# Weight look-ahead during the last V projection (`v_last`, the `ws` operand queue and its `whi`/`wlo` slots)

A Trainium2 kernel in Tile, reviewed for correctness before it was run.

## The reference

~~~python
import math
import jax
import jax.numpy as jnp
from jax import lax
import numpy as np
D_MODEL = 1024
BATCH = 1
SEQ = 512
DEPTH = 1
DEC_BATCH = 1
DEC_SEQ = 256
PAST_LEN = 128
N_META = 16
NORM_EPS = 1e-6
SSM_WIDTH = D_MODEL // 2
SSM_GROUP = 16
SSM_GROUPS = SSM_WIDTH // SSM_GROUP
SSM_STATE = 64
SSM_DT_MIN = 1e-3
SSM_DT_MAX = 1e-1
RET_HEADS = 4
RET_QK_DIM = 128
RET_V_DIM = 2 * RET_QK_DIM
RET_QK_WIDTH = RET_HEADS * RET_QK_DIM
RET_V_WIDTH = RET_HEADS * RET_V_DIM
RET_CHUNK = 128
ROPE_BASE = 10000.0
D_FF = ((-(-8 * D_MODEL // 3) + 255) // 256) * 256
IN_SPLITS = (SSM_WIDTH, RET_QK_WIDTH, RET_QK_WIDTH, RET_V_WIDTH, RET_V_WIDTH, D_MODEL, D_MODEL)
IN_WIDTH = sum(IN_SPLITS)
IN_SPLIT_POINTS = tuple(sum(IN_SPLITS[:i + 1]) for i in range(len(IN_SPLITS) - 1))
kernel_name = "hybrid_s5_retention_encoder"
def _rmsnorm(x, g):
    xf = x.astype(jnp.float32)
    return xf * lax.rsqrt(jnp.mean(xf * xf, axis=-1, keepdims=True) + NORM_EPS) * g.astype(jnp.float32)
def _rope(x, pos):
    half = x.shape[-1] // 2
    inv = ROPE_BASE ** (-jnp.arange(half, dtype=jnp.float32) / half)
    ang = pos[:, None] * inv[None, :]
    cos = jnp.cos(ang)[None, :, None, :]
    sin = jnp.sin(ang)[None, :, None, :]
    x1, x2 = x[..., :half], x[..., half:]
    return jnp.concatenate([x1 * cos - x2 * sin, x1 * sin + x2 * cos], axis=-1)
def _cplx_scan_combine(e1, e2):
    a1r, a1i, b1r, b1i = e1
    a2r, a2i, b2r, b2i = e2
    return (a1r * a2r - a1i * a2i,
            a1r * a2i + a1i * a2r,
            a2r * b1r - a2i * b1i + b2r,
            a2r * b1i + a2i * b1r + b2i)
def _s5_branch(u, lam_re, lam_im, log_step, b_re, b_im, c_re, c_im, d_skip):
    f32 = jnp.float32
    bsz, seq_len, _ = u.shape
    ug = u.astype(f32).reshape(bsz, seq_len, SSM_GROUPS, SSM_GROUP)
    y = ug * d_skip.astype(f32).reshape(SSM_GROUPS, SSM_GROUP)
    a_shape = (1, seq_len, SSM_GROUPS, SSM_STATE)
    for direction in range(2):
        lr = lam_re[direction].astype(f32)
        li = lam_im[direction].astype(f32)
        dt = jnp.exp(log_step[direction].astype(f32))[:, None]
        mag = jnp.exp(lr * dt)
        ab_re = mag * jnp.cos(li * dt)
        ab_im = mag * jnp.sin(li * dt)
        den = lr * lr + li * li
        nr = ab_re - 1.0
        coef_re = (nr * lr + ab_im * li) / den
        coef_im = (ab_im * lr - nr * li) / den
        br = b_re[direction].astype(f32)
        bi = b_im[direction].astype(f32)
        bb_re = coef_re[..., None] * br - coef_im[..., None] * bi
        bb_im = coef_re[..., None] * bi + coef_im[..., None] * br
        bu_re = jnp.einsum('blgh,gph->blgp', ug, bb_re)
        bu_im = jnp.einsum('blgh,gph->blgp', ug, bb_im)
        a_re = jnp.broadcast_to(ab_re, a_shape)
        a_im = jnp.broadcast_to(ab_im, a_shape)
        _, _, s_re, s_im = lax.associative_scan(
            _cplx_scan_combine, (a_re, a_im, bu_re, bu_im), reverse=(direction == 1), axis=1)
        y = (y + jnp.einsum('blgp,ghp->blgh', s_re, c_re[direction].astype(f32))
             - jnp.einsum('blgp,ghp->blgh', s_im, c_im[direction].astype(f32)))
    return y.reshape(bsz, seq_len, SSM_WIDTH)
def _decay_matrix(log_gf, log_gb, n):
    i = jnp.arange(n)[:, None]
    j = jnp.arange(n)[None, :]
    df = jnp.maximum(i - j, 0).astype(jnp.float32)
    db = jnp.maximum(j - i, 0).astype(jnp.float32)
    return jnp.where(i >= j,
                     jnp.exp(log_gf[:, None, None] * df),
                     jnp.exp(log_gb[:, None, None] * db))
def _retention(q, k, v, log_gf, log_gb):
    bsz, seq_len = q.shape[:2]
    C = RET_CHUNK
    n_chunks = (seq_len - N_META) // C
    qm, km, vm = q[:, :N_META], k[:, :N_META], v[:, :N_META]
    def chunked(t):
        return t[:, N_META:].reshape(bsz, n_chunks, C, RET_HEADS, t.shape[-1])
    qr, kr, vr = chunked(q), chunked(k), chunked(v)
    s_real = jnp.einsum('bnchd,bnshd->bnhcs', qr, kr) * _decay_matrix(log_gf, log_gb, C)
    o_real = jnp.einsum('bnhcs,bnshe->bnche', s_real, vr)
    s_meta = jnp.einsum('bchd,bshd->bhcs', qm, km) * _decay_matrix(log_gf, log_gb, N_META)
    o_meta = jnp.einsum('bhcs,bshe->bche', s_meta, vm)
    pos_c = jnp.arange(C, dtype=jnp.float32)[:, None]
    pos_m = jnp.arange(N_META, dtype=jnp.float32)[:, None]
    xs = (jnp.moveaxis(qr, 1, 0), jnp.moveaxis(kr, 1, 0), jnp.moveaxis(vr, 1, 0))
    wq_f = jnp.exp(log_gf * (pos_c + 1.0))
    wk_f = jnp.exp(log_gf * (C - 1.0 - pos_c))
    carry_f = jnp.exp(log_gf * C)[None, :, None, None]
    state0 = jnp.einsum('bshd,bshe,sh->bhde', km, vm, jnp.exp(log_gf * (N_META - 1.0 - pos_m)))
    def fwd_step(state, chunk):
        qn, kn, vn = chunk
        out = jnp.einsum('bchd,bhde,ch->bche', qn, state, wq_f)
        state = carry_f * state + jnp.einsum('bshd,bshe,sh->bhde', kn, vn, wk_f)
        return state, out
    _, o_fwd = lax.scan(fwd_step, state0, xs)
    wq_b = jnp.exp(log_gb * (C - pos_c))
    wk_b = jnp.exp(log_gb * pos_c)
    carry_b = jnp.exp(log_gb * C)[None, :, None, None]
    def bwd_step(state, chunk):
        qn, kn, vn = chunk
        out = jnp.einsum('bchd,bhde,ch->bche', qn, state, wq_b)
        state = jnp.einsum('bshd,bshe,sh->bhde', kn, vn, wk_b) + carry_b * state
        return state, out
    state_meta, o_bwd = lax.scan(bwd_step, jnp.zeros_like(state0), xs, reverse=True)
    o_meta = o_meta + jnp.einsum('bchd,bhde,ch->bche', qm, state_meta,
                                 jnp.exp(log_gb * (N_META - pos_m)))
    o_real = o_real + jnp.moveaxis(o_fwd + o_bwd, 0, 1)
    return jnp.concatenate(
        [o_meta, o_real.reshape(bsz, n_chunks * C, RET_HEADS, RET_V_DIM)], axis=1)
def _encoder(x, meta_tokens, norm_mix_g, w_in, ssm_lam_re, ssm_lam_im, ssm_log_step,
             ssm_b_re, ssm_b_im, ssm_c_re, ssm_c_im, ssm_d, w_ssm_glu, ret_decay_logit,
             w_ret_out, w_out, norm_ffn_g, w_ffn_in, w_ffn_out, norm_final_g):
    f32 = jnp.float32
    bsz, seq, _ = x.shape
    seq_len = N_META + seq
    h = jnp.concatenate(
        [jnp.broadcast_to(meta_tokens.astype(f32)[None], (bsz, N_META, D_MODEL)), x.astype(f32)], axis=1)
    pos = jnp.arange(seq_len, dtype=f32)
    for layer in range(DEPTH):
        n1 = _rmsnorm(h, norm_mix_g[layer])
        proj = n1 @ w_in[layer].astype(f32)
        u, q, k, v, g_ret, gate_a, gate_b = jnp.split(proj, IN_SPLIT_POINTS, axis=-1)
        y_ssm = jax.nn.gelu(_s5_branch(u, ssm_lam_re[layer], ssm_lam_im[layer], ssm_log_step[layer],
                                       ssm_b_re[layer], ssm_b_im[layer], ssm_c_re[layer],
                                       ssm_c_im[layer], ssm_d[layer]))
        a_val, a_gate = jnp.split(y_ssm @ w_ssm_glu[layer].astype(f32), 2, axis=-1)
        branch_a = a_val * jax.nn.sigmoid(a_gate)
        q = _rope(q.reshape(bsz, seq_len, RET_HEADS, RET_QK_DIM), pos) * (RET_QK_DIM ** -0.5)
        k = _rope(k.reshape(bsz, seq_len, RET_HEADS, RET_QK_DIM), pos)
        v = v.reshape(bsz, seq_len, RET_HEADS, RET_V_DIM)
        log_g = jax.nn.log_sigmoid(ret_decay_logit[layer].astype(f32))
        o = _retention(q, k, v, log_g[0], log_g[1])
        o = o * lax.rsqrt(jnp.mean(o * o, axis=-1, keepdims=True) + NORM_EPS)
        o = o.reshape(bsz, seq_len, RET_V_WIDTH) * jax.nn.silu(g_ret)
        branch_b = o @ w_ret_out[layer].astype(f32)
        mixed = jax.nn.sigmoid(gate_a) * branch_a + jax.nn.sigmoid(gate_b) * branch_b
        h = h + mixed @ w_out[layer].astype(f32)
        n2 = _rmsnorm(h, norm_ffn_g[layer])
        ff_gate, ff_up = jnp.split(n2 @ w_ffn_in[layer].astype(f32), 2, axis=-1)
        h = h + (jax.nn.silu(ff_gate) * ff_up) @ w_ffn_out[layer].astype(f32)
    out = _rmsnorm(h, norm_final_g)
    return out[:, N_META:].astype(x.dtype)
def setup_inputs(seed: int = 0) -> dict:
    key = jax.random.key(seed)
    ks = jax.random.split(key, 24)
    f32 = jnp.float32
    def normal(k, shape):
        return jax.random.normal(k, shape, f32)
    def dense(k, fan_in, fan_out):
        return normal(k, (DEPTH, fan_in, fan_out)) * fan_in ** -0.5
    def gain(k, shape):
        return 1.0 + 0.02 * normal(k, shape)
    ssm_shape = (DEPTH, 2, SSM_GROUPS, SSM_STATE)
    b_shape = (DEPTH, 2, SSM_GROUPS, SSM_STATE, SSM_GROUP)
    c_shape = (DEPTH, 2, SSM_GROUPS, SSM_GROUP, SSM_STATE)
    n_idx = jnp.arange(SSM_STATE, dtype=f32)
    heads = jnp.arange(RET_HEADS, dtype=f32)
    decay_init = jnp.log(2.0 ** (5.0 + heads) - 1.0)
    return {
        "x_prompt": normal(ks[0], (BATCH, SEQ, D_MODEL)),
        "x_sample": normal(ks[1], (DEC_BATCH, DEC_SEQ, D_MODEL)),
        "meta_tokens": 0.5 * normal(ks[2], (N_META, D_MODEL)),
        "norm_mix_g": gain(ks[3], (DEPTH, D_MODEL)),
        "w_in": dense(ks[4], D_MODEL, IN_WIDTH),
        "ssm_lam_re": -0.5 + 0.01 * normal(ks[5], ssm_shape),
        "ssm_lam_im": jnp.pi * n_idx + 0.01 * normal(ks[6], ssm_shape),
        "ssm_log_step": jax.random.uniform(ks[7], (DEPTH, 2, SSM_GROUPS), f32,
                                           math.log(SSM_DT_MIN), math.log(SSM_DT_MAX)),
        "ssm_b_re": normal(ks[8], b_shape) * (2 * SSM_GROUP) ** -0.5,
        "ssm_b_im": normal(ks[9], b_shape) * (2 * SSM_GROUP) ** -0.5,
        "ssm_c_re": 0.5 * normal(ks[10], c_shape),
        "ssm_c_im": 0.5 * normal(ks[11], c_shape),
        "ssm_d": normal(ks[12], (DEPTH, SSM_WIDTH)),
        "w_ssm_glu": dense(ks[13], SSM_WIDTH, 2 * D_MODEL),
        "ret_decay_logit": decay_init + 0.01 * normal(ks[14], (DEPTH, 2, RET_HEADS)),
        "w_ret_out": dense(ks[15], RET_V_WIDTH, D_MODEL),
        "w_out": dense(ks[16], D_MODEL, D_MODEL),
        "norm_ffn_g": gain(ks[17], (DEPTH, D_MODEL)),
        "w_ffn_in": dense(ks[18], D_MODEL, 2 * D_FF),
        "w_ffn_out": dense(ks[19], D_FF, D_MODEL),
        "norm_final_g": gain(ks[20], (D_MODEL,)),
    }
def reference(x_prompt, x_sample, meta_tokens, norm_mix_g, w_in, ssm_lam_re, ssm_lam_im,
              ssm_log_step, ssm_b_re, ssm_b_im, ssm_c_re, ssm_c_im, ssm_d, w_ssm_glu,
              ret_decay_logit, w_ret_out, w_out, norm_ffn_g, w_ffn_in, w_ffn_out, norm_final_g):
    params = (meta_tokens, norm_mix_g, w_in, ssm_lam_re, ssm_lam_im, ssm_log_step,
              ssm_b_re, ssm_b_im, ssm_c_re, ssm_c_im, ssm_d, w_ssm_glu, ret_decay_logit,
              w_ret_out, w_out, norm_ffn_g, w_ffn_in, w_ffn_out, norm_final_g)
    y_prompt = _encoder(x_prompt, *params)
    y_sample = _encoder(x_sample, *params)
    return (y_prompt, y_sample)
_drawn_inputs = setup_inputs
def setup_inputs(seed=0):
    import zlib
    import numpy as np
    out = dict(_drawn_inputs(seed))
    spreads = {}
    factors = {'norm_mix_g': 3.965, 'ssm_lam_re': 8.0, 'norm_ffn_g': 4.087, 'norm_final_g': 2.958}
    for name, (base, spread) in spreads.items():
        noise = np.random.default_rng([zlib.crc32(name.encode()), seed]).standard_normal(out[name].shape)
        drawn = base * np.exp(spread * noise) if base else spread * noise
        out[name] = jnp.asarray(drawn.astype(out[name].dtype))
    for name, factor in factors.items():
        out[name] = (out[name] * factor).astype(out[name].dtype)
    return out
~~~

## The kernel before

This version deadlocked:

~~~text
DeadlockException: Deadlock detected!
Tile bank_3392 (needed by I-3419, InstMatmult from kernel.py::76) is waiting for a slot of tag 'bank' (without tag= or offset=, a tile's tag is its name) of pool 'pb' (bufs=6); all of that tag's slots are held by bank_3191, bank_3192, bank_3307, bank_3308, bank_3390, bank_3391.
Tile whi_3253 (needed by I-3254, InstActivation from kernel.py::87) is waiting for a slot of tag 'whi' (without tag= or offset=, a tile's tag is its name) of pool 'wk' (bufs=6); all of that tag's slots are held by whi_2893, whi_2897, whi_3195, whi_3199, whi_3243, whi_3248.
If the tiles on a line above must be live at the same time, raise bufs= for their tag or give some of them another tag.
  line 2191, in kernel: with tile.TileContext(nc) as tc:
~~~

Parts that the change does not touch are left out, as marked.

~~~python
import math
from collections import deque
import concourse.bass as bass
import concourse.tile as tile
from concourse import mybir
from concourse.masks import make_identity
F32 = mybir.dt.float32
F32R = mybir.dt.float32r
I32 = mybir.dt.int32
AF = mybir.ActivationFunctionType
ALU = mybir.AluOpType
PSUM = bass.MemoryType.PSUM
DRAM = bass.MemoryType.DRAM
D = 1024
NM = 16
SP = 512
SS = 256
NT = SP + SS
NA = NT + NM
KT = D // 128
H = 4
DV = 256
G = 32
DFF = 2816
KF = DFF // 128
EPS = 1e-6
MAGIC = 12582912.0
QSCALE = 128 ** -0.5
SPILL = 10
WR = 3
WH = 6
EARLY = (1, 2)
AH = 6
WARM = 24
NPLAIN = 20
NC = 3
PV = ((1, 0, 1, 0), (0, 1, 0, 1))
ZR = (0, 1, 0, 1)
PL = {3: (1, 1, 0, 0), 5: (1, 1, 0, 0), 6: (0, 0, 0, 0)}
PLAN = (2, 1, 1, 1)
GE = ((1, 1, 0, 1), (1, 1, 1, 1), (1, 1, 1, 1), (1, 0, 1, 1))
RS = ((1, 1, 1, 0), (1, 1, 1, 1), (1, 1, 0, 1), (1, 1, 1, 1))
DE = ((1, 1, 1, 1), (1, 1, 0, 1), (1, 1, 1, 1), (1, 1, 0, 1))
VLP = (0, 1, 2)
SEQ = 'B Z0 A D KS VM KM F V0 KL QD F C F F V1 F V2 KT S2 F F KU ST QL KR F F O2 S1 VL F Z2 F QU S0 O1 QR F DL Z1 QS F O0 F ZL'
HALF = 3.84
E_T = (1.9, 0.72)
R_T = (13.5, 0.997)
X_T = (45, 1.361)
S_T = (2.0, 4.8, 7.6, 10.4, 14, 20, 27, 34, 41, 48)
T_FREE = 82.607
C_DT = 2.446
Y_T = (73, 3.91)
N0 = 11
def build(nc, tc, I, O):
    V = nc.vector
    A = nc.scalar
    P = nc.gpsimd
    T = nc.tensor
    def pool(name, bufs=1, side=None, space=None):
# ... lines 61 to 67 left out
        return tc.tile_pool(name=name, bufs=bufs, **kw)
# ... lines 69 to 88 left out
    MUL, ADD, SUB = ALU.mult, ALU.add, ALU.subtract
# ... lines 90 to 98 left out
    uscr = dr.tile([512, 8, 99], F32, name="uscr")
    yscr = dr.tile([512, 8, 97], F32, name="yscr")
    kdscr = dr.tile([G, 16, 15, 16], F32, name="kdscr")
    fbscr = dr.tile([G // 4, 128, 2, 4, 128], F32, name="fbscr")
    kqscr = dr.tile([2 * H, 128, NA], F32, name="kqscr")
    vscr = dr.tile([H, 128, 6, DV], F32, name="vscr")
    vmscr = dr.tile([H, 2 * NM, DV], F32, name="vmscr")
    zscr = dr.tile([H, 128, 6, DV], F32, name="zscr")
    tabscr = dr.tile([H, 128, 6, 256], F32, name="tabscr")
    gascr = dr.tile([KT, 128, NT], F32, name="gascr")
    gbscr = dr.tile([KT, 128, NT], F32, name="gbscr")
# ... lines 110 to 113 left out
    def pair():
        return pp.tile([128, 2, 512], F32, name="pair", tag="pair")
    def single():
        return p1.tile([128, 512], F32, name="single", tag="single")
    cp = enter(pool("cp"))
    ident = cp.tile([128, 128], F32, name="ident")
    make_identity(nc, ident)
    mhalf = cp.tile([128, 8], F32, name="mhalf")
    P.memset(mhalf, -0.5)
    zero8 = cp.tile([128, 8], F32, name="zero8")
# ... lines 124 to 127 left out
    def load(src, p=None):
        if p is None:
            r = wk.tile([128, 1024], F32, name="wraw", tag="wraw", bufs=WR)
        else:
            r = p.tile([128, 1024], F32, name="wrax", tag="wrax")
        nc.sync.dma_start(out=r, in_=src)
        return r
    def convert(x, eng=V, p=wk, bufs=WH, tag="w"):
        hi = p.tile([128, 512], F32R, name="whi", tag=tag + "hi", bufs=bufs)
        lo = p.tile([128, 512], F32R, name="wlo", tag=tag + "lo", bufs=bufs)
# ... lines 138 to 141 left out
    def staged(x):
        hi = wk.tile([128, 512], F32R, name="whi", tag="whi", bufs=WH)
# ... lines 144 to 147 left out
        def rest():
            lo = wk.tile([128, 512], F32R, name="wlo", tag="wlo", bufs=WH)
# ... lines 150 to 167 left out
    class Ops:
        def __init__(self, src, ahead):
            self.src, self.q, self.ahead = src, deque(), ahead
        def fill(self, n):
            while len(self.q) < n:
# ... lines 173 to 176 left out
        def next(self):
            self.fill(1)
            w = self.q.popleft()
            self.fill(self.ahead)
            return w
        def two(self):
# ... lines 183 to 292 left out
    def rstd_of(ss, width, p, n=1, parts=128):
        r = p.tile([128, n], F32, name="rstd", tag="rstd", bufs=4)
        v = p.tile([128, n], F32, name="rvar", tag="rvar", bufs=4)
        y = p.tile([128, n], F32, name="rtmp", tag="rtmp", bufs=4)
# ... lines 297 to 307 left out
    def rstd_from(part, ss, p, n=1):
        r, v, y = (p.tile([128, n], F32, name=m, tag=f"{m}{n}", bufs=3) for m in ("rstd", "rvar", "rtmp"))
# ... lines 310 to 324 left out
        return r
    ws = Ops(weights(), 0)
    n1p_cm = pool("n1p", side="right")
    n1p = enter(n1p_cm)
    n1 = [n1p.tile([128, KT, n], F32R, name=f"n1{s}") for s, n in (("hi", NA + NM), ("lo", NA))]
    sp_cm = pool("sp", side="right")
    sp = enter(sp_cm)
    lgc = cp.tile([128, 8], F32, name="lgc")
    dcols = cp.tile([128, 6, 4], F32, name="dcols")
    carry = cp.tile([128, 4], F32, name="carry")
    wm = cp.tile([16, 4], F32, name="wm")
    dlg = cp.tile([128, 8], F32, name="dlg")
    midx = cp.tile([16, 1], F32, name="midx")
    prm = sp.tile([128, 3, G], F32, name="prm")
    Bb = sp.tile([128, 2, G, 16], F32, name="Bb")
    Cc = sp.tile([128, 2, G, 16], F32, name="Cc")
    pwF = sp.tile([128, 2, 9, G], F32, name="pwF")
    Dg = sp.tile([48, 16, G], F32, name="Dg")
    dcol = sp.tile([48, G], F32, name="dcol")
    eye = sp.tile([48, 16], F32, name="eye")
    nb = [0]
    tp = []
    def tmp(n=G, dt=F32):
        nb[0] += 1
        return tp[-1].tile([128, n], dt, name=f"pt{nb[0]}", tag="pt", bufs=44 if tp[-1] is x0 else 12)
# ... lines 350 to 383 left out
    pw = sp.tile([128, 2, 9, G], F32, name="pw")
    sc = pwE = None
    def s5_params():
# ... lines 387 to 451 left out
        def powers():
            for st, n in ((1, 1), (2, 2), (4, 4)):
                ts_ = [x0.tile([128, 4, G], F32, name="pq", tag="pq", bufs=4)[:, :n] for _ in range(4)]
# ... lines 455 to 464 left out
        bts = [x0.tile([128, G, 16], F32, name="bt", tag="bt", bufs=2) for _ in range(2)]
# ... lines 466 to 514 left out
    gmix = x0.tile([128, D], F32, name="gmix")
    braw = x0.tile([128, 2, G, 16], F32, name="braw")
    xts = [x0.tile([128, D], F32, name="xt", tag="xt", bufs=7) for _ in range(7)]
    nxs = [x0.tile([128, D], F32, name="nx", tag="nx", bufs=7) for _ in range(7)]
# ... lines 519 to 547 left out
    def row_scale(i):
        n = rows[i]
        ss = x0.tile([128, 1], F32, name="ss", tag="ss", bufs=4)
# ... lines 551 to 604 left out
    def u_out(m):
        us = s5.tile([128, 8, 99], F32, name="us", tag="us", bufs=2)
# ... lines 607 to 615 left out
    def decay_params():
        w = [x0.tile([128, 8], F32, name=f"dp{i}") for i in range(4)]
        e, x, y, z = w
        k = x0.tile([128, 8], I32, name="dpk")
# ... lines 620 to 665 left out
    to_features(2)
    uws[0] = ws.two()
    n1_hi(1)
    n1_lo(1)
# ... lines 670 to 673 left out
    scale_row(3)
    uws[1] = ws.two()
    row_scale(4)
    to_features(3)
# ... lines 678 to 680 left out
    scale_row(4)
    uws[2] = ws.two()
    row_scale(5)
    to_features(4)
# ... lines 685 to 697 left out
    u_block(0, 1)
    uws[3] = ws.two()
    step(1000)
    leave(x0_cm)
# ... lines 702 to 705 left out
    Vt = s5.tile([128, G, 99], F32, name="Vt")
    X = s5.tile([128, 2, G, 99], F32, name="X")
    BK = 4
    NB = G // BK
    spare = []
    def gbank(b, pwt, t0, Bm, neg):
        gs = slice(b * BK, (b + 1) * BK)
        er9, ei9 = (s5t.tile([128, BK, 9, 16], F32, name=n, tag=n, bufs=2)
# ... lines 714 to 727 left out
        else:
            tm = tn = s5.tile([128, BK, 8, 16], F32, name="tm", tag="tm", bufs=1)
# ... lines 730 to 737 left out
    def e_lane():
        def transposed(e):
            et = s5.tile([128, 2, BK, 128], F32, name="et", tag="et", bufs=2)
# ... lines 741 to 801 left out
    def table_lane():
        bms = [s5t.tile([128, 2, BK, 48], F32, name=f"bm{i}") for i in range(2)]
# ... lines 804 to 806 left out
        for b in range(NB + 2):
# ... lines 808 to 825 left out
            if 0 < b < NB + 1:
# ... lines 827 to 829 left out
                ks = s5t.tile([48, BK, 9, 16], F32, name="ks", tag="ks", bufs=2)
# ... lines 831 to 841 left out
    GK = 2 * math.sqrt(2 / math.pi)
    def y_lane():
# ... lines 844 to 846 left out
        def load_t(b2):
            tables(2 * b2 + 1)
            tg = s5.tile([128, 2 * BK, 128], F32, name="tg", tag="tg", bufs=2)
# ... lines 850 to 853 left out
        def load_f(b):
            tables(b)
            fb = s5.tile([128, 2, BK, 128], F32, name="fb", tag="et", bufs=2)
            nc.sync.dma_start(out=fb, in_=fbscr[b])
            return fb
        def carried(b):
            gs = slice(b * BK, (b + 1) * BK)
            sy = s5.tile([128, 2, BK, 97], F32, name="sy", tag="us", bufs=2)
# ... lines 862 to 874 left out
        for b in range(NB + 1):
# ... lines 876 to 890 left out
            if b > 0:
                c = b - 1
                psv = pss.pop(c)
                if c % 2 == 0:
                    yss[c // 2] = s5.tile([128, 2 * BK, 97], F32, name="ys", tag="ys", bufs=2)
                ys = yss[c // 2]
                t1 = s5.tile([128, BK, 97], F32, name="gt1", tag="tm", bufs=1)
# ... lines 898 to 911 left out
    def ret_tables():
        def rt(tag):
            return s5.tile([128, 2, 256], F32, name="rt", tag=tag, bufs=2)
# ... lines 915 to 938 left out
    KH = [slice(0, 4), slice(4, 8)]
    TH = [slice(0, 384), slice(384, 768)]
# ... lines 941 to 951 left out
    def sums_lane():
        for c in range(4):
            x, y = (tc_.tile([128, 384], F32, name=n, tag=n) for n in ("sx", "sy"))
# ... lines 955 to 968 left out
    rel = s5.tile([128, 2, 256], F32, name="rel")
    jrow = s5.tile([128, 256], F32, name="jrow")
# ... lines 971 to 982 left out
    def run_event(name):
        nonlocal tn1, tc_
        if name == "free":
# ... lines 986 to 992 left out
            for op in (T4, T3, T2):
                nops[op] = [tn1.tile([128, 4, 384], F32R, name=f"n1t{op}{x}") for x in ("hi", "lo")]
# ... lines 995 to 1001 left out
    def bank():
        banked[0] += 1
        return pb.tile([128, 512], F32, name="bank", tag="bank")
    def small(name, bufs=1):
        return gp.tile([128, 384], F32, name=name, tag=name, bufs=bufs)
# ... lines 1007 to 1009 left out
    def product(op, ops, kt=4, onto=None):
        w = ws.next()
        ps = bank()[:, :384] if onto is None else onto
        for k in range(kt):
# ... lines 1014 to 1054 left out
    def hilo(name, shape, src, eng=V, p=None):
        p = p or hp
        hi = p.tile(shape, F32R, name=name + "hi", tag=name + "hi")
        lo = p.tile(shape, F32R, name=name + "lo", tag=name + "lo")
# ... lines 1059 to 1061 left out
    def tab(h, name, j, bufs=1, p=None):
        t = (p or hp).tile([128, 2, 256], F32, name=name, tag=name, bufs=bufs)
        nc.sync.dma_start(out=t, in_=tabscr[h][:, 2 * j:2 * j + 2])
        return t
    def rotated(i, n):
        x = (hp if i % 2 else ha).tile([128, NA], F32, name="kr", tag="qr" if i % 2 else "kr", bufs=1 + i % 2)
        s = ha.tile([128, NA], F32, name="sw", tag="sw", bufs=1)
# ... lines 1069 to 1097 left out
    def dm_load(h):
        if h < H:
            st[h]["dm"] = tab(h, "dm", 0)
    def q_turn(h):
        if h < H:
            turn(st[h]["qr"], st[h]["qs"])
    def q_rope(h):
        if h < H:
            tt(V, st[h]["qr"], st[h]["qr"], st[h]["qs"], ADD)
    def q_split(h):
        if h < H:
            st[h]["q"] = hilo("qT", [128, NT], st[h]["qr"])
    def q_decay(h):
        qr, wq = st[h]["qr"], st[h]["wq"]
        tt(P, wq[:, 1], qr[:, 0:256], wq[:, 1], MUL)
        qf = qr.rearrange("p (n c) -> p n c", n=3)
        tt(P, qf, qf, wq[:, 0:1].to_broadcast([128, 3, 256]), MUL)
        st[h]["qf"], st[h]["qb"] = qf, wq[:, 1]
    VP = (2, 0, 1)
    def vr():
        return ha.tile([128, 2, DV], F32, name="vr", tag="vr", bufs=2)
    def vm_load(h):
        if h < H:
            st[h]["vmr"] = vr()[:NM]
            nc.sync.dma_start(out=st[h]["vmr"], in_=vmscr[h].rearrange("(i p) c -> p i c", i=2))
    def v_load(h, i):
        if h < H:
            st[h]["vr", i] = vr()
            nc.sync.dma_start(out=st[h]["vr", i], in_=vscr[h][:, 2 * VP[i]:2 * VP[i] + 2])
    def vm_split(h):
        vmr = st[h]["vmr"]
        tt(P, vmr[:, 0], vmr[:, 0], vmr[:, 1], ADD)
        st[h]["vm"] = hilo("vm", [16, DV], vmr[:, 0], p=ha)
        v_load(h, 1)
    def v_split(h, i):
        if i == 0:
            st[h]["v"] = [hp.tile([128, 6, DV], F32R, name=n, tag=n) for n in ("vhi", "vlo")]
        j = 2 * VP[i]
        vhi, vlo = (x[:, j:j + 2] for x in st[h]["v"])
        act(vhi, st[h]["vr", i], AF.Copy)
        tt(P if i in VLP else V, vlo, st[h]["vr", i], raw(vhi), SUB)
        if i == 0:
            v_load(h, 2)
    def k_states(h):
        kwT = st[h]["kwT"]
        ps = bank()
        for j in range(4):
            T.transpose(ps[:, j * 128:(j + 1) * 128], kwT[:, j * 128:(j + 1) * 128], ident)
        st[h]["kw"] = hilo("kw", [128, 512], ps, p=ha)
    def k_meta(h):
        ps = bank()
        T.transpose(ps[:16, :128], st[h]["kr"][:, NT:], ident)
        kmw = ha.tile([16, 128], F32, name="kmw", tag="kmw")
        ts(V, kmw, ps[:16, :128], wm[:, h:h + 1], MUL)
        st[h]["km"] = hilo("km", [16, 128], kmw, p=ha)
    def states(h):
        vhi, vlo = st[h]["v"]
        kw = st[h]["kw"]
        S0 = hp.tile([128, DV], F32, name="S0", tag="S0")
        S1 = hp.tile([128, DV], F32, name="S1", tag="S1")
        Sb = hp.tile([128, DV], F32, name="Sb", tag="Sb")
        pm = bank()
        mm3(pm[:, :256], st[h]["km"], st[h]["vm"], True, True)
        act(S0, pm[:, :256], AF.Copy)
        ps = bank()
        for j in range(2):
            mm3(ps[:, :256], [x[:, j * 128:(j + 1) * 128] for x in kw], [vhi[:, j], vlo[:, j]], j == 0, j == 1)
        for j in range(2, 4):
            mm3(ps[:, 256:], [x[:, j * 128:(j + 1) * 128] for x in kw], [vhi[:, j], vlo[:, j]], j == 2, j == 3)
        stt(S1, S0, carry[:, h:h + 1], ps[:, :256], MUL, ADD)
        act(Sb, ps[:, 256:], AF.Copy)
        st[h]["S"] = (S0, S1, Sb)
    def scores(h, ch):
        khl, qhl, dm = st[h]["k"], st[h]["q"], st[h]["dm"]
        ps = bank()
        for s_ in range(2):
            k0 = 256 * ch + 128 * s_
            mm3(ps[:, s_ * 256:(s_ + 1) * 256], [x[:, k0:k0 + 128] for x in khl],
                [x[:, 256 * ch:256 * ch + 256] for x in qhl], True, True)
        sr = hp.tile([128, 512], F32, name="sr", tag="sr", bufs=1)
        tt(V, sr, ps, dm.rearrange("p a b -> p (a b)"), MUL)
        st[h]["s", ch] = hilo("sT", [128, 512], sr)
    def outs(h, ch):
        vhi, vlo = st[h]["v"]
        S0, S1, Sb = st[h]["S"]
        qf, qb = st[h]["qf"], st[h]["qb"]
        shl = st[h]["s", ch]
        po = bank()
        for ct in range(2):
            o = po[:, ct * 256:(ct + 1) * 256]
            ql = slice(128 * ct, 128 * ct + 128)
            for s_ in range(2):
                mm3(o, [x[:, s_ * 256 + 128 * ct:s_ * 256 + 128 * ct + 128] for x in shl],
                    [vhi[:, 2 * ch + s_], vlo[:, 2 * ch + s_]], s_ == 0, False)
            if ch == 0:
                mm(o, qb[:, ql], Sb, False, False)
            mm(o, qf[:, ch, ql], (S1 if ch == 1 else S0), False, True)
        ss = hp.tile([128, 2], F32, name="ssr", tag="ssr", bufs=3)
        zo = hp.tile([128, 2, DV], F32, name="zo", tag="zo", bufs=1)
        for ct in range(2):
            act(zo[:, ct], po[:, ct * 256:(ct + 1) * 256], AF.Square, accum_out=ss[:, ct:ct + 1])
        st[h]["z", ch] = zo, po, rstd_of(ss, DV, hp, 2)
    def z_out(h, ch):
        zo, po, r = st[h]["z", ch]
        for ct in range(2):
            ts(V, zo[:, ct], po[:, ct * 256:(ct + 1) * 256], r[:, ct:ct + 1], MUL)
        nc.sync.dma_start(out=zscr[h][:, 2 * ch:2 * ch + 2], in_=zo)
    filler = gate_pairs()
    def f(n=1):
        for _ in range(n):
            next(filler, None)
    t1s = {}
    def t1_sum(c, eng):
        x = small(("q1", "u1", "u2")[c]) if c < 3 else hp.tile([128, 512], F32, name="sr", tag="sr", bufs=1)[:, :384]
        b1 = hp.tile([128, 2, DV], F32, name="zo", tag="zo", bufs=1).rearrange("p a b -> p (a b)")[:, :384]
        rsum(x, T1, c, eng)
        rsum(b1, B11, c, eng)
        tt(eng, x, x, b1, SUB)
        t1s[c] = x
    def b_start():
        nonlocal gp, hp, ha, pb
        leave(s5_cm)
        leave(cms["tc"])
        leave(p1_cm)
        leave(pp_cm)
        cms["pb"] = pool("pb", bufs=6, space=PSUM)
        pb = enter(cms["pb"])
        stg.extend(pb.tile([128, 512], F32, name="stg", tag="stg", bufs=2) for _ in range(2))
        cms["gp"] = pool("gp", side="right")
        gp = enter(cms["gp"])
        cms["ha"] = pool("ha", side="right")
        ha = enter(cms["ha"])
        cms["hp"] = pool("hp")
        hp = enter(cms["hp"])
        tabs.extend(ha.tile([128, SP + NM], F32, name=n) for n in ("cosT", "sinT"))
    tabs = []
    def b_steps():
        k_load(0)
        yield
        nc.sync.dma_start(out=tabs[0], in_=I["cosT"])
        nc.sync.dma_start(out=tabs[1], in_=I["sinT"])
        t1_sum(0, P)
        yield
        q_load(0)
        t1_sum(1, V)
        yield
        k_turn(0)
        yield
        vm_load(0)
        v_load(0, 0)
        k_rope(0)
        yield
        q_turn(0)
        t1_sum(2, V)
        yield
        dm_load(0)
        q_rope(0)
        yield
        q_split(0)
        t1_sum(3, V)
        yield
        fetch(NPLAIN + 3)
    def stage():
        return s5.tile([128, NA], F32, name="sgst", tag="sgst", bufs=2)
    def kq_unit(i):
        meta = 0 if i % 2 else NM
        w = ws.two()
        ps = pair()
        s = stage()
        for b in range(2):
            n = 384 + meta * b
            for kh in range(2):
                for k in range(4 * kh, 4 * kh + 4):
                    mm3(ps[:, b, :n], wsl(w, k * 128, 128), [x[:, k, 384 * b:384 * b + n] for x in n1],
                        k == 0, k == KT - 1)
                if kh == 0:
                    yield HALF / 2
            act(s[:, 384 * b:384 * b + n], ps[:, b, :n], AF.Copy, scale=QSCALE if i % 2 else 1.0)
            yield HALF / 2
        nc.sync.dma_start(out=kqscr[i][:, :NT + meta], in_=s[:, :NT + meta])
    def v_unit(h):
        ws.ahead = 2
        w = []
        for g in ((0, 1), (2, 3), (4, 5, 6)):
            pr = pair()
            ps = [pr[:, 0, :DV], pr[:, 1, :DV]] + ([single()[:2 * NM, :DV]] if len(g) > 2 else [])
            for kh in range(2):
                if len(w) < 4:
                    w += ws.two()
                for p, j in zip(ps, g):
                    v_block(p, j, w, kh)
                    yield HALF / 3
            s = stage()
            act(s[:, :512].rearrange("p (j c) -> p j c", j=2), pr[:, :, :DV], AF.Copy)
            nc.sync.dma_start(out=vscr[h][:, g[0]:g[0] + 2], in_=s[:, :512].rearrange("p (j c) -> p j c", j=2))
            if len(g) > 2:
                s = stage()
                act(s[:2 * NM, :DV], ps[2], AF.Copy)
                nc.sync.dma_start(out=vmscr[h], in_=s[:2 * NM, :DV])
    def v_last(h):
        w = []
        pre = b_steps()
        for g in ((0, 1), (2, 3), (4, 5, 6)):
            ps = [bank() for _ in g]
            for kh in range(2):
                if len(w) < 4:
                    w += ws.two()
                for p, j in zip(ps, g):
                    v_block(p[:128 if j < 6 else 2 * NM, :DV], j, w, kh)
                    next(pre, None)
                if len(g) > 2 and kh == 0:
                    ws.fill(3)
            for p, j in zip(ps, g):
                n = 128 if j < 6 else 2 * NM
                s = small("c", NC)[:n, :DV]
                act(s, p[:n, :DV], AF.Copy)
                nc.sync.dma_start(out=vscr[h][:, j] if j < 6 else vmscr[h], in_=s)
        for _ in pre:
            pass
    def plain_units():
        for i in range(2 * H):
            yield from kq_unit(i)
        for h in range(H - 1):
            yield from v_unit(h)
    next(lanes["e"])
    u_out(0)
    u_block(1, 1)
    u_out(1)
    u_block(2, 1)
    u_out(2)
    u_block(3, 0)
    ws.fill(2)
    next(lanes["e"])
    u_block(3, 1)
    fetch(6)
    u_out(3)
    nc.sync.dma_start(out=rel, in_=I["rel"])
    nc.sync.dma_start(out=jrow, in_=I["jrow"])
    ws.ahead = WH - 2
    passed(0)
    for t in plain_units():
        passed(t)
    passed(1000)
    for g in lanes.values():
        for _ in g:
            pass
    b_start()
    v_last(H - 1)
    ws.ahead = 3
    def z_load(h):
        if h < H:
            z = g2.tile([128, 6, DV], F32, name="z", tag="z", bufs=2)
            nc.sync.dma_start(out=z, in_=zscr[h])
            zs[h] = z
    zs = {}
    g2 = None
    def z_start():
        nonlocal g2
        leave(cms["ha"])
        cms["g2"] = pool("g2", side="right")
        g2 = enter(cms["g2"])
        z_load(0)
        z_load(1)
    def t1_split(h, c):
        if h == 0:
            n1_split(T1, c, t1s[c])
    for h in range(H):
        calls = {
            "KS": lambda: k_split(h), "VM": lambda: vm_split(h), "Z0": lambda: z_out(h - 1, 0) if h else 0,
            "V0": lambda: v_split(h, 0), "KT": lambda: k_states(h), "KM": lambda: k_meta(h), "QD": lambda: q_decay(h),
            "V1": lambda: v_split(h, 1), "V2": lambda: v_split(h, 2), "KL": lambda: k_load(h + 1),
            "S2": lambda: scores(h, 2), "VL": lambda: (vm_load(h + 1), v_load(h + 1, 0)),
            "ST": lambda: states(h), "KU": lambda: k_turn(h + 1), "KR": lambda: k_rope(h + 1),
            "O2": lambda: outs(h, 2), "S1": lambda: scores(h, 1), "QL": lambda: q_load(h + 1),
            "Z2": lambda: z_out(h, 2), "O1": lambda: outs(h, 1), "S0": lambda: scores(h, 0),
            "QU": lambda: q_turn(h + 1), "Z1": lambda: z_out(h, 1), "DL": lambda: dm_load(h + 1),
            "QR": lambda: q_rope(h + 1), "O0": lambda: outs(h, 0), "QS": lambda: q_split(h + 1), "F": f, "ZL": lambda: z_start() if h == H - 1 else 0,
            "A": lambda: t1_split(h, 0), "B": lambda: t1_split(h, 1), "C": lambda: t1_split(h, 2),
            "D": lambda: t1_split(h, 3),
        }
        for name in SEQ.split():
            calls[name]()
    z_out(H - 1, 0)
    f(100)
    leave(cms["hp"])
    zt_cm = pool("ztp")
    ztp = enter(zt_cm)
    def operand(p, op):
        return [p.tile([128, 4, 384], F32R, name=f"z{op}{x}") for x in ("hi", "lo")]
    zops = {op: operand(ztp, op) for op in (B11, B21, B22, T1)}
    def z_features(h, r, c, sg):
        yield
        yield
        ps = bank()[:, :384]
        for i in range(3):
            T.transpose(ps[:, i * 128:i * 128 + 128], zs[h][:, 3 * c + i, r * 128:(r + 1) * 128], ident)
        k = 2 * (h % 2) + r
        op = (T1 if c else B11) if h < 2 else (B22 if c else B21)
        x = zr[k] if op == T1 else sg
        tt(V, x, ps, sg, MUL)
        yield
        if op == T1:
            for t in zops[B11]:
                tt(V, x, x, raw(t[:, k]), SUB)
            yield
        z_split(op, k, x)
        if not c:
            nc.sync.dma_start(out=zxscr[op][k], in_=x)
        yield
        if op == B22:
            tt(P if ZR[k] else V, zr[k], x, zr[k], SUB)
    def z_split(op, k, x, eng=V):
        hi, lo = (t[:, k] for t in zops[op])
        act(hi, x, AF.Copy)
        tt(eng, lo, x, raw(hi), SUB)
    todo = []
    def g_done(h, r, c, x):
        s = g2.tile([128, 384], F32, name="gs", tag="gs", bufs=4)
        act(s, x, AF.Sigmoid)
        tt((V, P)[DE[h][2 * r + c]], s, x, s, MUL)
        todo.append(z_features(h, r, c, s))
    def forward():
        for t in list(todo):
            if next(t, todo) is todo:
                todo.remove(t)
    zr_cm = pool("zr")
    zrp = enter(zr_cm)
    zr = [zrp.tile([128, 384], F32, name=f"zr{i}") for i in range(4)]
    zxscr = {op: dr.tile([4, 128, 384], F32, name=f"zxscr{op}") for op in (B11, B21)}
    for h in range(H):
        if h:
            z_load(h + 1)
        for _ in gate_pair(h, g_done):
            forward()
    first = {}
    for op in (B11, T1):
        for m in range(2):
            first[m, op] = product(op, zops)
            forward()
    while todo:
        forward()
    leave(cms["g2"])
    leave(cms["gp"])
    leave(cms["tn"])
    leave(n1p_cm)
    zt2_cm = pool("zt2")
    zt2 = enter(zt2_cm)
    gl_cm = pool("glp", side="right")
    glp = enter(gl_cm)
    zops.update({op: operand(zt2, op) for op in (T2, T3, T4)})
    yT = [glp.tile([128, 4, NT], F32R, name=f"yT{x}") for x in ("hi", "lo")]
    def slot(name="sgb"):
        return glp.tile([128, 2, 384], F32, name=name, tag="sgb", bufs=8)
    def small(name):
        return glp.tile([128, 384], F32, name=name, tag=name, bufs=2)
    def z_load_back(op):
        ts_ = [slot("zb") for _ in range(2)]
        for i, t in enumerate(ts_):
            nc.sync.dma_start(out=t, in_=zxscr[op][2 * i:2 * i + 2].rearrange("k p c -> p k c"))
        return [t[:, c] for t in ts_ for c in range(2)]
    t3, t4 = z_load_back(B11), z_load_back(B21)
    def z_less(dst, a, b, es):
        for c in range(4):
            tt((V, P)[es[c]], dst[c], a[c], b[c], SUB)
    def z_splits(op, src):
        for c in range(4):
            z_split(op, c, src[c], P if PL[op][c] else V)
    sgbs = []
    def sgb_load(m):
        t = slot()
        nc.sync.dma_start(out=t, in_=gbscr[m].rearrange("p (b c) -> p b c", b=2))
        sgbs.append(t)
    def gated(m, c, x):
        tt((V, P)[GE[m // 2][2 * (m % 2) + c]], sgbs[m][:, c], x, sgbs[m][:, c], MUL)
    def ret_pair(i, ps=None):
        q1, q5, u2, c12 = (small(n) for n in ("q1", "q5", "u", "c12"))
        if ps:
            u, y = ps
            act(q1, u, AF.Copy)
            act(q5, y, AF.Copy)
            yield
        else:
            u = product(B11, zops)
            act(q1, u, AF.Copy)
            yield
        c = small("c")
        tt(V, c, product(B21, zops), q1, ADD)
        gated(2 * i, 0, c)
        yield
        if not ps:
            y = product(T1, zops)
            act(q5, y, AF.Copy)
            yield
        product(B22, zops, onto=y)
        yield
        product(T2, zops, onto=u)
        act(u2, u, AF.Copy)
        tt(V, c12, y, u2, ADD)
        gated(2 * i, 1, c12)
        yield
        product(T3, zops, onto=u)
# ... lines 1499 to 1504 left out
    def y_load(m):
        yr = glp.tile([128, 8, 97], F32, name="yr", tag="yr", bufs=2)
# ... lines 1507 to 1554 left out
    mx2 = [mxps[0].tile([128, KT, 384], F32R, name=f"mx2{s}") for s in ("hi", "lo")]
    mx1 = [mxps[1].tile([128, KT, 384], F32R, name=f"mx1{s}") for s in ("hi", "lo")]
# ... lines 1557 to 1561 left out
    for m in range(KT):
        sga = glp.tile([128, 2, 384], F32, name="sga", tag="yr", bufs=2)
        nc.sync.dma_start(out=sga, in_=gascr[m].rearrange("p (b c) -> p b c", b=2))
        w = ws.two()
        psg = glu_block(w, 512)
        sg = [small(n) for n in ("q1", "q5")]
# ... lines 1568 to 1579 left out
    hres = hp2.tile([128, 6, D], F32, name="hres")
    gffn = hp2.tile([128, D], F32, name="gffn")
# ... lines 1582 to 1588 left out
    n2 = [[n2pa.tile([128, 4, 384], F32R, name=f"n2{op}{s}") for s in ("hi", "lo")] for op in range(2)]
# ... lines 1590 to 1649 left out
    def weights_b():
# ... lines 1651 to 1658 left out
        yield from ffn_units()
    ws = Ops(weights_b(), WH - 2)
    accs = [bank() for _ in range(6)]
    def mx_tile(i, k):
        return [x[:, k, 128 * (i % 3):128 * (i % 3) + 128] for x in (mx1 if i < 3 else mx2)]
    for k in range(KT):
        w = ws.next()
        for i in range(6):
            mm3(accs[i], mx_tile(i, k), w, k == 0, k == KT - 1)
    ws.ahead = 0
    wos = [ws.next() for _ in range(KT)]
    for i in range(6):
        hs = hres[:, i, 0:512]
# ... lines 1672 to 1684 left out
    def rows_first(ps, j, mid):
        b1 = wx.tile([128, 4, 128], F32, name="b1", tag="b1", bufs=3)
# ... lines 1687 to 1693 left out
    def rows_second(ps, j, nx, mid):
# ... lines 1695 to 1699 left out
        x3, x4 = (wx.tile([128, 4, 128], F32, name="xc", tag="xc", bufs=2) for _ in range(2))
# ... lines 1701 to 1727 left out
    def row_stats(i):
        nx = wx.tile([128, D], F32, name="nx2", tag="nx2", bufs=2)
        ss = wx.tile([128, 1], F32, name="ss", tag="ss", bufs=4)
# ... lines 1731 to 1740 left out
    for i in range(6):
        if i == 3:
# ... lines 1743 to 1745 left out
            n2 += [[n2pb.tile([128, 4, 384], F32R, name=f"n2{op}{s}") for s in ("hi", "lo")]
                   for op in range(2, 7)]
        ps = col_half(i)
        if i == 4:
            ws.fill(2)
        if i == 5:
            ws.fill(6)
        add_half(i, ps)
        nxs[i] = row_stats(i)
        if i == 0:
            scale_rows(0, *nxs[0])
        else:
# ... lines 1758 to 1761 left out
            else:
                rows_second(pt, i - 4, nxs[i - 1][0], mid)
    ws.fill(6)
    pre = {(m, op): product(op, n2) for m in EARLY for op in (B11, B21)}
    ws.fill(4)
    pt = rows_transposed(nxs[5][0])
    rows_second(pt, 2, nxs[5][0], lambda: ws.fill(4))
    for op in (B11, B21):
        pre[0, op] = product(op, n2)
# ... lines 1771 to 1776 left out
    def small(name, bufs=1):
        return f1.tile([128, 384], F32, name=name, tag=name, bufs=bufs)
    early = {}
    for m in (0,) + EARLY:
# ... lines 1781 to 1783 left out
        early[m] = pre[m, B11], c11
    ws.ahead = 4
    ws.fill(4)
    gfin = gffn
    def h11(i):
# ... lines 1789 to 1796 left out
    ffscr = dr.tile([SPILL, 128, NT], F32, name="ffscr")
# ... lines 1798 to 1867 left out
    for m in range(KF):
        fr = fp.tile([128, NT], F32, name="fr", tag="fr", bufs=KF - SPILL)
# ... lines 1870 to 1885 left out
    for n in ("ahi", "alo"):
        f2r.tile([128, 384], F32R, name=n, tag=n, bufs=AH)
    def fback():
        return f2r.tile([128, NT], F32, name="fback", tag="fback", bufs=SPILL)
    def w21():
        return f2r.tile([128, 1024], F32, name="w21", tag="w21", bufs=6)
# ... lines 1892 to 1897 left out
    def halves_of(a, w, stage):
        ahi = f2r.tile([128, 384], F32R, name="ahi", tag="ahi", bufs=AH)
        whi = wk.tile([128, 512], F32R, name="whi", tag="whi", bufs=WH)
# ... lines 1901 to 1907 left out
        def rest():
            alo = f2r.tile([128, 384], F32R, name="alo", tag="alo", bufs=AH)
            wlo = wk.tile([128, 512], F32R, name="wlo", tag="wlo", bufs=WH)
# ... lines 1911 to 1914 left out
    class Pair:
# ... lines 1916 to 1919 left out
        def load(self, hf):
# ... lines 1921 to 1925 left out
            else:
                t = f2r.tile([128, 1024], F32, name="w20", tag="w20", bufs=3)
# ... lines 1928 to 1999 left out
    def slot8(i):
        return pc.tile([128, 512], F32, name=f"acc{i % 8}", tag=f"acc{i % 8}")
# ... lines 2002 to 2007 left out
    fss = f2.tile([128, 12], F32, name="fss")
# ... lines 2009 to 2011 left out
    def row_tile():
        return f2.tile([128, 512], F32, name="yq", tag="yq", bufs=7)
# ... lines 2014 to 2023 left out
    def square(h, s):
        yo = f2.tile([128, 512], F32, name="yo", tag="yo", bufs=1)
# ... lines 2026 to 2180 left out
def kernel(**inputs):
# ... lines 2182 to 2185 left out
    ins = {k: nc.dram_tensor(f"in_{k}", a.shape, F32, kind="ExternalInput").ap() for k, a in arrays.items()}
    outs = {
        "yp": nc.dram_tensor("out_yp", (SP, D), F32, kind="ExternalOutput").ap(),
        "ys": nc.dram_tensor("out_ys", (SS, D), F32, kind="ExternalOutput").ap(),
# ... lines 2190 to 2195 left out
~~~

## The change

The last V projection keeps four converted weight pairs live across all three of its token groups, while the queue behind it already starts on the gate weights. The change sets the queue's look-ahead to one for this unit. The converted weights should then fit the six `whi` slots until the first two weight pairs are dead. The existing `ws.fill(3)` restores the depth before the main loop.

~~~diff
--- before.py
+++ after.py
@@ -1294,8 +1294,9 @@
                 s = stage()
                 act(s[:2 * NM, :DV], ps[2], AF.Copy)
                 nc.sync.dma_start(out=vmscr[h], in_=s[:2 * NM, :DV])
     def v_last(h):
+        ws.ahead = 1
         w = []
         pre = b_steps()
         for g in ((0, 1), (2, 3), (4, 5, 6)):
             ps = [bank() for _ in g]
~~~

## The check

The check is the build for the chip, then a run in the instruction-level simulator with its race detector on. The run must end, and the outputs must be finite and agree with the reference within bounds. The ways it can end:

A. it passes
B. a data race: two accesses to the same memory (SBUF, PSUM or DRAM) that nothing orders, a PSUM bank conflict among them
C. a semaphore race: a wait that different increments can meet, or an increment or clear that is not ordered with a wait and can change what the wait sees
D. deadlock or hang: instructions wait on each other for ever, whether the build finds the cycle, the simulator stops, or the run times out
E. NaN or inf turns up in an output or on the way
F. wrong values: finite, but they differ from the reference by more than the check allows
G. a read of memory that was never written or still holds another tile's data, or an access out of bounds
H. the build refuses the kernel: no space, an operand or instruction that the hardware rules do not allow, or a check of the builder such as low-precision accumulation
I. the chip stops the program with an error

## The review, before the run

**What held what before.** The reported cycle can be rebuilt from the tile numbers.

- `v_last` takes 2 + 2 + 3 = 7 tiles from `bank()`, and `pb` has `bufs=6`. `bank_3392` (j = 6) therefore needs the slot of `bank_3191`, which `act(s, p[:n, :DV], AF.Copy)` of group one frees.
- The list `w` holds four pairs until group three: `whi_2893`, `whi_2897`, `whi_3195` and `whi_3199`. `whi_3243` and `whi_3248` fill the six slots of `WH`.
- `whi_3253` is a seventh, requested at the second `ws.two()`, before `bank_3307`. Its ACT instruction I-3254 precedes the group-one evacuation.
- It waits for `whi_2893`, whose last reader is group three with kh = 0. That includes the block waiting on `bank_3392`. The cycle is closed.

**The count now.** The inherited `ws.ahead` was 2 (from `v_unit`), yet three `whi` were requested at the second `two()`. So the gate part of `weights()` converts one tile beyond what it has yielded. That agrees with `staged`, which writes `hi` first and leaves `lo` to `rest()`. It also agrees with the absence of `wlo` from the deadlock report.

- First `two()` with ahead 1: it takes the two queued pairs a and b, and converts c.
- Second `two()`: it takes c, converts and takes d, then draws one gate weight. Live: a, b, c, d, the yielded gate weight and one staged, which is 6 = `WH`. Nothing on ACT waits before the evacuations of groups one and two.
- Group three: `bank_3392` gets the slot of `bank_3191`, now evacuated. The kh = 0 products run and a and b die, provided `v_block` reads `w[0]` and `w[1]` only for kh = 0. The sizes say so: 8 × 256 columns over four 512-wide tiles.
- `ws.fill(3)` comes after those products in program order. Live: c, d, three queued and one staged, again 6. Even a seventh would wait only for the kh = 1 products, which need no later ACT work.

**Main loop.** `ws.ahead = 3` follows `v_last`. One weight in use, three queued and one staged make 5 of 6. This is the same state as the old code intended.

**Raw weights.** `WR = 3`. The two V raws are fully converted by the second `two()`. `fetch(NPLAIN + 3)` comes in the ninth step of `b_steps`, at the first block of group three. The id gap from `bank_3392` to I-3419 (12 matmuls, one tile, one DMA, 12 matmuls) shows that it loads one raw. The conversion of d moves later but stays ahead of that load.

**Evacuation buffers.** `small("c", NC)` has 3 slots. The fourth evacuation waits for the first store on the sync queue. Ahead of that store is `q_load(0)`, whose `sw` slot (`bufs=1`) frees at `k_rope(0)`, earlier in program order than the group-two evacuation. No cycle.

**PSUM.** `pb` has 6 `bank` and 2 `stg` tiles, which are all eight banks the Trainium skill gives in "PSUM — Partial Sum Buffer". Each V block has its own bank, so interleaving kh over the blocks clears no other group's written bits.

**Races, values, reads.** No address, shape, dtype or arithmetic changes. Only the conversion of d and the later gate conversions move. Tile derives the ordering of these tiles. `stg` exists before the first gate conversion, because `b_start()` precedes `v_last(H - 1)`. The store shapes match: [128, 256] to `vscr[h][:, j]` and [32, 256] to `vmscr[h]`.

**Least trust.** The first gate yield in `weights()` is not shown. If it allocates three `whi` before yielding, the seventh request returns ahead of the group-one evacuation and the same cycle stands. Two `stg` buffers and the reported numbers fit one tile of look-ahead better. A second risk is a later slot deadlock that the first one hid, since the earlier version never got past this point.

Chances: A 74%, B 3%, C 1%, D 15%, E 1%, F 2%, G 2%, H 2%, I 0%.

Forecast: A.

## The result

The version passed the check.

## Why

**What the earlier run decides.** The two versions differ only in `ws.ahead = 1` at the head of `v_last`. Without it the build reports a deadlock over two tags. With it the check passes, so the look-ahead during this unit decides the outcome.

**The old cycle in code order.** `v_last` asks for 2 + 2 + 3 banks, and the seven reported bank tiles match that.

1. `whi_2893` comes before any of the unit's banks. It is still in `w` when group three runs.
2. Group one takes `bank_3191` and `bank_3192`. `whi_3195` and `whi_3199` follow.
3. `whi_3243`, `whi_3248` and `whi_3253` follow, still before `bank_3307`. By the count of `if len(w) < 4: w += ws.two()`, they belong to the second `two()`.
4. After group one's kh = 1 blocks comes its evacuation, `act(s, p[:n, :DV], AF.Copy)`.
5. Group two follows, then `bank_3390` to `bank_3392`. I-3419 is the matmul that needs `bank_3392`, the block for j = 6.
6. The last reader of `whi_2893` is that j = 6 block with kh = 0, if `v_block` reads `w[0]` for kh = 0 alone, as the sizes say.

I-3254 is the later claimant and wants a slot that `whi_2893` holds until step 6. I-3419 wants the bank that `bank_3191` holds until step 4. `bank_3390` and `bank_3391` already have slots, and a slot is given at first write. The tensor engine had therefore reached group three, and only the evacuation can still have held `bank_3191`. That the evacuation stood behind I-3254 on the scalar engine is inferred, because the report names only the two waiters.

**Why it holds now.** The second `two()` takes c, converts and takes d, then fills to one gate weight, with one more `hi` begun by the generator. With a and b that makes six `whi`, exactly `WH = 6`. No seventh is requested ahead of group one's evacuation, so `bank_3191` is freed and j = 6 gets its bank.

`ws.fill(3)` stands under `if len(g) > 2 and kh == 0:`, after group three's kh = 0 blocks. By then a and b have had their last readers. Live are c, d, three queued and one begun, again six. `ws.ahead = 3` after `v_last` then gives one in use, three queued and one begun.

**Slips that would break it.** Keeping the inherited `ws.ahead = 2` from `v_unit` is the shown failure. By the same count, any `hi` beyond the `WH` slots requested before group one's evacuation would close the same cycle. Examples are `WH = 5`, or a generator that begins two tiles beyond its yield (not run).

**Other places.** The fourth `small("c", NC)` waits for the first store on the sync queue. `q_load(0)` stands ahead of that store and by the review's count needs only `k_rope(0)`, the fifth step, which precedes group two's evacuation in code. In PSUM, six `bank` and two `stg` tiles fill the eight banks, and each V block has a bank to itself. Access patterns, shapes and arithmetic do not change. The pass bears out that no second slot cycle lay behind the first.

**Not settled.** The bodies of `Ops.two`, `weights()` and `v_block` are not printed. The figure of one tile beyond the yield is read from the three `whi` requested at the second `two()` under a look-ahead of two, and from `staged`. The count leaves no spare `whi` slot, and the pass does not show whether one really is spare. No run shows what the shorter look-ahead costs in time.

## On a chip

The change only moves weight conversions later, and nothing shown is a run on a chip, so timing there is open. The Trainium skill page "PSUM — Partial Sum Buffer" says that two engines on one bank and quadrant at once raise an error. The code gives every V block its own bank, and Tile serialises same-bank accesses within a tensor.

## The review in hindsight

The review was right. The deciding step was to rebuild the cycle from the tile numbers before counting the new version: seven banks against six, a seventh `whi` before `bank_3307`, and `whi_2893` alive until group three. It then counted again with `ws.ahead = 1` and found six against `WH = 6`. It also checked that `ws.fill(3)` falls after the last readers of a and b.

One support is weaker than it was made to look. The review said that the one-tile look-ahead "also agrees with the absence of `wlo` from the deadlock report". A `lo` is computed from its `hi`, so a `wlo` belonging to `whi_3253` could not have been ready and need not have appeared in any case. The three `whi` numbers before `bank_3307`, against an inherited look-ahead of two, and the shape of `staged` carry that point.

The doubts it kept, the first gate yield and a hidden second deadlock, were fair given the lines left out. The run answered the second. It bears out that the first did no harm here.

## What to carry to other kernels

When a prefetch queue shares slots with operands that stay live across several groups, count the live tiles at each refill, including any that a generator begins before it yields. Then, where `tc.manual_schedule` fixes the engine's order, find the instruction that frees the other scarce resource, here the PSUM evacuation, and check that no request beyond the slot count stands before it on the same engine. A look-ahead inherited from an earlier unit should be counted again for each unit with different lifetimes. Tile numbers in a deadlock report give the code order needed for that count.
